# Output projection block order, opening matmuls of the first projection, and the mLSTM gate-row spread in float32r

A Trainium2 kernel in raw Bass, reviewed for correctness before it was run.

## The reference

~~~python
import math
import jax, jax.numpy as jnp
from jax import lax
import numpy as np
D_MODEL = 2048
BATCH = 1
SEQ = 256
DEPTH = 2
CHUNK = 64
QBLOCK = 128
N_MIXERS = 2
N_SB_LAYERS = (DEPTH + 1) // 2
N_ML_LAYERS = DEPTH // 2
EPS = 1e-6
SB_HEADS = 16
SB_HEAD_DIM = D_MODEL // SB_HEADS
SB_WIDTH = SB_HEADS * SB_HEAD_DIM
ML_HEADS = 8
ML_QK_DIM = (D_MODEL // 2) // ML_HEADS
ML_V_DIM = D_MODEL // ML_HEADS
ML_QK_WIDTH = ML_HEADS * ML_QK_DIM
ML_V_WIDTH = ML_HEADS * ML_V_DIM
ML_IN_WIDTH = 2 * ML_QK_WIDTH + 2 * ML_V_WIDTH + 2 * ML_HEADS
N_GROUPS = 4
EXPERTS_PER_GROUP = 8
N_EXPERTS = N_GROUPS * EXPERTS_PER_GROUP
TOP_K = 2
EXPERT_FF = D_MODEL // 8
kernel_name = "hybrid_stickbreaking_mlstm_hmoe"
def rmsnorm(x, g):
    xf = x.astype(jnp.float32)
    y = xf * lax.rsqrt(jnp.mean(xf * xf, axis=-1, keepdims=True) + EPS)
    return (y * g.astype(jnp.float32)).astype(x.dtype)
def stick_breaking_mixer(h, w_in, w_out):
    B, S, _ = h.shape
    qkv = h @ w_in
    q, k, v = jnp.split(qkv, 3, axis=-1)
    to_heads = lambda a: a.reshape(B, S, SB_HEADS, SB_HEAD_DIM).transpose(0, 2, 1, 3).astype(jnp.float32)
    q = to_heads(q) * (SB_HEAD_DIM ** -0.5)
    k, v = to_heads(k), to_heads(v)
    outs = []
    for blk in range(S // QBLOCK):
        t0 = blk * QBLOCK
        kn = t0 + QBLOCK
        qb, kb, vb = q[:, :, t0:kn], k[:, :, :kn], v[:, :, :kn]
        z = jnp.einsum('bhqd,bhkd->bhqk', qb, kb)
        t_idx = t0 + jnp.arange(QBLOCK)[:, None]
        s_idx = jnp.arange(kn)[None, :]
        mask = s_idx < t_idx
        log_1m = jnp.where(mask, jax.nn.log_sigmoid(-z), 0.0)
        suffix = lax.cumsum(log_1m, axis=3, reverse=True) - log_1m
        A = jnp.where(mask, jnp.exp(jax.nn.log_sigmoid(z) + suffix), 0.0)
        outs.append(jnp.einsum('bhqk,bhkd->bhqd', A, vb))
    o = jnp.concatenate(outs, axis=2)
    o = o.transpose(0, 2, 1, 3).reshape(B, S, SB_WIDTH).astype(h.dtype)
    return o @ w_out
def _mlstm_chunk_step(carry, inp):
    C, n, m = carry
    qc, kc, vc, ic, fc = inp
    L = qc.shape[2]
    b = jnp.cumsum(fc, axis=-1)
    bL = b[..., -1]
    causal = jnp.tril(jnp.ones((L, L), dtype=bool))
    D = b[..., :, None] - b[..., None, :] + ic[..., None, :]
    D = jnp.where(causal, D, -1e30)
    m_inter = b + m[..., None]
    m_t = jnp.maximum(m_inter, jnp.max(D, axis=-1))
    W = jnp.einsum('bhtd,bhsd->bhts', qc, kc) * jnp.where(causal, jnp.exp(D - m_t[..., None]), 0.0)
    inter = jnp.exp(m_inter - m_t)
    num = inter[..., None] * jnp.einsum('bhtd,bhde->bhte', qc, C) + jnp.einsum('bhts,bhse->bhte', W, vc)
    den = inter * jnp.einsum('bhtd,bhd->bht', qc, n) + jnp.sum(W, axis=-1)
    h = num / jnp.maximum(jnp.abs(den), jnp.exp(-m_t))[..., None]
    key_log = bL[..., None] - b + ic
    m_new = jnp.maximum(bL + m, jnp.max(key_log, axis=-1))
    decay = jnp.exp(key_log - m_new[..., None])
    carry_scale = jnp.exp(bL + m - m_new)
    C_new = carry_scale[..., None, None] * C + jnp.einsum('bhs,bhsd,bhse->bhde', decay, kc, vc)
    n_new = carry_scale[..., None] * n + jnp.einsum('bhs,bhsd->bhd', decay, kc)
    return (C_new, n_new, m_new), h
def mlstm_mixer(h, w_in, b_i, b_f, g_head, w_out):
    B, S, _ = h.shape
    NC = S // CHUNK
    proj = (h @ w_in).astype(jnp.float32)
    q, k, v, o, i_raw, f_raw = jnp.split(
        proj, np.cumsum([ML_QK_WIDTH, ML_QK_WIDTH, ML_V_WIDTH, ML_V_WIDTH, ML_HEADS]).tolist(), axis=-1)
    i_log = i_raw + b_i.astype(jnp.float32)
    f_log = jax.nn.log_sigmoid(f_raw + b_f.astype(jnp.float32))
    def chunked(a, d):
        return a.reshape(B, NC, CHUNK, ML_HEADS, d).transpose(1, 0, 3, 2, 4)
    qc = chunked(q, ML_QK_DIM) * (ML_QK_DIM ** -0.5)
    kc = chunked(k, ML_QK_DIM)
    vc = chunked(v, ML_V_DIM)
    ic = i_log.reshape(B, NC, CHUNK, ML_HEADS).transpose(1, 0, 3, 2)
    fc = f_log.reshape(B, NC, CHUNK, ML_HEADS).transpose(1, 0, 3, 2)
    init = (jnp.zeros((B, ML_HEADS, ML_QK_DIM, ML_V_DIM), jnp.float32),
            jnp.zeros((B, ML_HEADS, ML_QK_DIM), jnp.float32),
            jnp.zeros((B, ML_HEADS), jnp.float32))
    _, hs = lax.scan(_mlstm_chunk_step, init, (qc, kc, vc, ic, fc))
    hs = hs.transpose(1, 0, 3, 2, 4).reshape(B, S, ML_HEADS, ML_V_DIM)
    hs = hs * lax.rsqrt(jnp.mean(hs * hs, axis=-1, keepdims=True) + EPS)
    hs = hs.reshape(B, S, ML_V_WIDTH) * g_head.astype(jnp.float32)
    out = (jax.nn.sigmoid(o) * hs).astype(h.dtype)
    return out @ w_out
def hierarchical_moe(h, w_group, b_group, w_expert, b_expert, w1, w3, w2):
    B, S, D = h.shape
    t = h.reshape(B * S, D)
    g_logits = (t @ w_group + b_group).astype(jnp.float32)
    p_group = jax.nn.softmax(g_logits, axis=-1)
    g_sel = jnp.argmax(g_logits, axis=-1)
    p_sel = jnp.take_along_axis(p_group, g_sel[:, None], axis=-1)
    e_logits = (t @ w_expert + b_expert).astype(jnp.float32).reshape(-1, N_GROUPS, EXPERTS_PER_GROUP)
    e_sel = jnp.take_along_axis(e_logits, g_sel[:, None, None], axis=1)[:, 0]
    top_v, top_i = lax.top_k(e_sel, TOP_K)
    w = jax.nn.softmax(top_v, axis=-1) * p_sel
    e_idx = g_sel[:, None] * EXPERTS_PER_GROUP + top_i
    gates = jnp.sum(jax.nn.one_hot(e_idx, N_EXPERTS, dtype=jnp.float32) * w[..., None], axis=1)
    hid = jax.nn.silu(jnp.einsum('td,edf->tef', t, w1)) * jnp.einsum('td,edf->tef', t, w3)
    hid = hid * gates[..., None].astype(hid.dtype)
    out = jnp.einsum('tef,efd->td', hid, w2)
    return out.reshape(B, S, D)
def setup_inputs(seed: int = 0) -> dict:
    key = jax.random.key(seed)
    ks = jax.random.split(key, 20)
    f32 = jnp.float32
    nrm = lambda k, shape, scale: jax.random.normal(k, shape, f32) * scale
    x = nrm(ks[0], (BATCH, SEQ, D_MODEL), 1.0)
    norm_mix = 1.0 + nrm(ks[1], (DEPTH, D_MODEL), 0.01)
    norm_ffn = 1.0 + nrm(ks[2], (DEPTH, D_MODEL), 0.01)
    norm_final = 1.0 + nrm(ks[3], (D_MODEL,), 0.01)
    sb_w_in = nrm(ks[4], (N_SB_LAYERS, D_MODEL, 3 * SB_WIDTH), D_MODEL ** -0.5)
    sb_w_out = nrm(ks[5], (N_SB_LAYERS, SB_WIDTH, D_MODEL), SB_WIDTH ** -0.5)
    ml_w_in = nrm(ks[6], (N_ML_LAYERS, D_MODEL, ML_IN_WIDTH), D_MODEL ** -0.5)
    ml_b_i = nrm(ks[7], (N_ML_LAYERS, ML_HEADS), 0.1)
    ml_b_f = jnp.linspace(3.0, 6.0, ML_HEADS, dtype=f32)[None, :] + nrm(ks[8], (N_ML_LAYERS, ML_HEADS), 0.1)
    ml_g_head = 1.0 + nrm(ks[9], (N_ML_LAYERS, ML_V_WIDTH), 0.01)
    ml_w_out = nrm(ks[10], (N_ML_LAYERS, ML_V_WIDTH, D_MODEL), ML_V_WIDTH ** -0.5)
    moe_w_group = nrm(ks[11], (DEPTH, D_MODEL, N_GROUPS), D_MODEL ** -0.5)
    moe_b_group = nrm(ks[12], (DEPTH, N_GROUPS), 0.01)
    moe_w_expert = nrm(ks[13], (DEPTH, D_MODEL, N_EXPERTS), D_MODEL ** -0.5)
    moe_b_expert = nrm(ks[14], (DEPTH, N_EXPERTS), 0.01)
    moe_w1 = nrm(ks[15], (DEPTH, N_EXPERTS, D_MODEL, EXPERT_FF), D_MODEL ** -0.5)
    moe_w3 = nrm(ks[16], (DEPTH, N_EXPERTS, D_MODEL, EXPERT_FF), D_MODEL ** -0.5)
    moe_w2 = nrm(ks[17], (DEPTH, N_EXPERTS, EXPERT_FF, D_MODEL), EXPERT_FF ** -0.5)
    return {"x": x, "norm_mix": norm_mix, "norm_ffn": norm_ffn, "norm_final": norm_final,
            "sb_w_in": sb_w_in, "sb_w_out": sb_w_out,
            "ml_w_in": ml_w_in, "ml_b_i": ml_b_i, "ml_b_f": ml_b_f, "ml_g_head": ml_g_head,
            "ml_w_out": ml_w_out,
            "moe_w_group": moe_w_group, "moe_b_group": moe_b_group,
            "moe_w_expert": moe_w_expert, "moe_b_expert": moe_b_expert,
            "moe_w1": moe_w1, "moe_w3": moe_w3, "moe_w2": moe_w2}
def reference(x, norm_mix, norm_ffn, norm_final, sb_w_in, sb_w_out,
              ml_w_in, ml_b_i, ml_b_f, ml_g_head, ml_w_out,
              moe_w_group, moe_b_group, moe_w_expert, moe_b_expert, moe_w1, moe_w3, moe_w2):
    for i in range(DEPTH):
        h = rmsnorm(x, norm_mix[i])
        j = i // N_MIXERS
        if i % N_MIXERS == 0:
            x = x + stick_breaking_mixer(h, sb_w_in[j], sb_w_out[j])
        else:
            x = x + mlstm_mixer(h, ml_w_in[j], ml_b_i[j], ml_b_f[j], ml_g_head[j], ml_w_out[j])
        h = rmsnorm(x, norm_ffn[i])
        x = x + hierarchical_moe(h, moe_w_group[i], moe_b_group[i], moe_w_expert[i], moe_b_expert[i],
                                 moe_w1[i], moe_w3[i], moe_w2[i])
    return rmsnorm(x, norm_final)
_drawn_inputs = setup_inputs
def setup_inputs(seed=0):
    import zlib
    import numpy as np
    out = dict(_drawn_inputs(seed))
    spreads = {}
    factors = {'norm_final': 34.599,
     'ml_b_i': 64.0,
     'ml_g_head': 13.208,
     'moe_b_group': 2.768,
     'moe_b_expert': 2.706}
    for name, (base, spread) in spreads.items():
        noise = np.random.default_rng([zlib.crc32(name.encode()), seed]).standard_normal(out[name].shape)
        drawn = base * np.exp(spread * noise) if base else spread * noise
        out[name] = __import__('jax').numpy.asarray(drawn.astype(out[name].dtype))
    for name, factor in factors.items():
        out[name] = (out[name] * factor).astype(out[name].dtype)
    return out
~~~

## The kernel before

This version passed the check below.

Parts that the change does not touch are left out, as marked.

~~~python
from contextlib import ExitStack
import numpy as np
import concourse.bass as bass
from concourse import mybir
F32 = mybir.dt.float32
F32R = mybir.dt.float32r
I32 = mybir.dt.int32
ALU = mybir.AluOpType
ACT = mybir.ActivationFunctionType
AX = mybir.AxisListType.X
P = 128
D = 2048
T = 256
TB = T // P
KT = D // P
EPS = 1e-6
SB_HEADS, SB_DH = 16, 128
ML_HEADS, ML_DQ, ML_DV = 8, 128, 256
GROUPS, PER_GROUP = 4, 8
EXPERTS = GROUPS * PER_GROUP
FF = D // 8
ROUTER = GROUPS + EXPERTS
CAP = 32
QUAD = P // CAP
NQUAD = EXPERTS // QUAD
HILO = 3
SLOT = 2048
EARLY = {2: 17, 3: 20, 4: 4}
AT_ATTENDED = {10: 21, 11: 1, 12: 2, 13: 3, 14: 5}
COLS = 512
CSLOT = 4
TRI = 384
CLAMP = 40.0
LARGEST = 1e38
SBG = 4
MLG = 2
NGROUP = 4
GATE_M = 5 * ML_HEADS
ROUTER_PARTS = ((0, 6), (6, 11), (11, 16))
LAYER_LOADS = 2 * len(ROUTER_PARTS) + 2
SMALL_LOADS = 4 + 2 * (KT // 4) + 4
XC = D // COLS
BANKS = ["T0", "T1", "A0", "A1", "G0", "G1", "S0", "S1"]
ARENA = 5920
RAW = 3
RING = 17
PLACES = 22
FIRST_PLACES = [21, 20, 11, 12, 15, 16, 4, 7, 0, 1, 5, 8, 3, 6, 9, 10, 2, 13, 17, 18, 14, 19, 11, 12]
SECOND_PLACES = [20, 4, 7, 15, 0, 1, 5, 8, 3, 6, 9, 10, 17, 18, 13, 14, 2, 19, 11, 12, 15, 20, 4, 7]
LAST_PLACES = 2 * [0, 1, 5, 8, 6, 9, 7, 10, 3, 15, 20, 4]
MIDDLE_PLACES = [0, 8, 1, 9, 17, 10, 18, 11, 2, 12, 3, 13, 4, 6, 5, 7, 14, 15, 19, 20, 12, 13, 2, 3]
MIDDLE_STARTS = [j for j in range(6 * QUAD) if (j % 4 < 2 if j < 4 * QUAD else j % 2 == 0)]
MIDDLE_LOADS = [MIDDLE_PLACES[j] for j in MIDDLE_STARTS]
NMIDDLE = NQUAD - 3
PLACES_OF = (FIRST_PLACES, SECOND_PLACES, MIDDLE_PLACES, LAST_PLACES)
MIX_SLOTS = 12 * NGROUP + 16
LAST_PARTS = ((0, 512), (512, 512), (1024, 512), (1536, 256), (1792, 256))
PART_OF_UNIT = (0, 0, 1, 1, 2, 2, 3, 4)
LAST_SLOTS = ((16, 17), (18, 19), (20, 21), (22,), (23,))
OUT_PIECES = [(0, slice(0, D // 4)), (0, slice(D // 4, D // 2)), (0, slice(D // 2, D)),
              (1, slice(0, D // 2)), (1, slice(D // 2, D))]
OUT_ORDER = [(0, 0), (0, 1), (0, 2), (1, 0), (1, 1), (1, 2), (0, 3), (1, 3),
             (2, 0), (2, 1), (2, 2), (2, 3), (3, 2), (3, 3), (3, 0), (3, 1)]
FIRST_BLOCK, LAST_BLOCK = (0, 0, 0, 2), (3, 3, 3, 1)
SB_STEPS = [(2, "score", 0), (6, "score", 1), (14, "suffix", 0), (18, "suffix", 1),
            (20, "score", 2), (26, "out", 0), (28, "score", 3), (30, "out", 1),
            (38, "suffix", 2), (42, "suffix", 3), (50, "out", 2), (54, "out", 3),
            (7, "parts", 0), (10, "parts", 1), (25, "parts", 2), (33, "parts", 3)]
FIRST_STEPS = [(1 + n, "squares", n) for n in range(8)] + [(13, "rstd", 0), (27, "row", 0)]
ROUTER_STEPS = [(66, "turn", 0), (74, "turn", 1), (82, "logits", 0), (90, "logits", 1), (104, "turn", 2),
                (114, "logits", 2), (126, "turn one", 0), (129, "logits one", 0), (130, "turn one", 1), (131, "logits one", 1)]
ML_STEPS = [(0, "score", 0), (4, "sigmoid", 0), (8, "score", 1), (12, "num", 0), (20, "gate", 0),
            (27, "num", 1), (29, "sigmoid", 1), (11, "open", 0), (33, "open", 1), (36, "gate", 1), (39, "join", 0), (54, "join", 1)]
QUERY_STEPS = [(17, "query", 0)]
PART_STEPS = [(17 + 16 * n, "part", n) for n in range(4)]
PART_BANKS = "GSGS"
SPLIT_READS = 9 + 7 * (NGROUP - 1)
GATE_STEPS = (FIRST_STEPS + [(34, "gates", 0), (54, "columns", 0)] + [(66 + 3 * n, "spread", n) for n in range(8)])
FIRST_X_STEPS = ([(9 + n if n < XC else 17 + n - XC, "squares", n) for n in range(8)]
                 + [(21, "rstd", 0), (38, "row", 0)])
def schedule(steps, slots, ends, scale=1.0, more=(), split_from=2):
    found = [(8 * (j - 2), 0, "split", j) for j in range(split_from, slots)]
    found += [(int(at * scale), 1 + n / 100, name, k) for n, (at, name, k) in enumerate(steps)]
    found += [(at, 0.5, "chunk", c) for c, at in enumerate(ends)]
    found += [(at, 2, name, k) for at, name, k in more]
    return [(at, name, k) for at, _, name, k in sorted(found)]
TURN_BANKS = (("T0", "T1", "A0", "A1", "S0", "S1", "T0", "T1"), ("T0", "T1", "A0", "A1", "T0", "T1", "S0", "S1"))
GROUP_ENDS = (32, 64, 96)
FIRST_X_ENDS = (40, 64, 96)
OUT_ENDS = (56, 64, 96, 128)
SCHEDULES = {}
for _layer, _steps in ((0, SB_STEPS), (1, ML_STEPS)):
    SCHEDULES[_layer, "first"] = (schedule(GATE_STEPS + QUERY_STEPS, 14, GROUP_ENDS) if _layer else
                                  schedule(FIRST_X_STEPS, 14, FIRST_X_ENDS, split_from=3))
    SCHEDULES[_layer, "group"] = (schedule(_steps + QUERY_STEPS, 14, GROUP_ENDS) if _layer else
                                  [x for x in schedule(_steps, 14, GROUP_ENDS, more=PART_STEPS)
                                   if x[1:] not in (("chunk", 0), ("chunk", 1))])
    SCHEDULES[_layer, "out"] = schedule(_steps, 16, OUT_ENDS, 0.75, ROUTER_STEPS)
def bank_uses():
    total = {b: 0 for b in BANKS}
    first = {}
    def phase(name, **n):
# ... lines 103 to 120 left out
def build(nc, x_in, norm_mix, norm_ffn, norm_final, sb_w_in, sb_w_out, ml_w_in, ml_b_i, ml_b_f,
# ... lines 122 to 125 left out
    with ctx:
# ... lines 127 to 134 left out
        def sem(name):
            return ctx.enter_context(nc.semaphore(name))
        KB = 1024
# ... lines 138 to 198 left out
                return view.rearrange(f"p ({names}) -> p {names}", **sizes) if len(shape) > 1 else view
        rstd_row = arena[:, ARENA - T:]
        diag = arena_three[:, 0:TB * P].rearrange("p (b t) -> p b t", b=TB)
        scale_rows = arena[:, 0:2 * P].rearrange("p (n k) -> p n k", n=2)
        r = Region(arena)
        qT, kT = r(SBG, T), r(SBG, T)
        v_raw = r(TB, COLS)
        neg_at = r.at
        neg_suffix, neg_ones = r(P), r(P)
        neg_suffix_r = at("neg_suffix_r", arena_at + 4 * neg_at, [P, P], F32R)
        neg_ones_r = at("neg_ones_r", arena_at + 4 * (neg_at + P), [P, P], F32R)
        gate_w = r(KT // 4, 2, 4, ML_HEADS)
        squares_at = 4912
        squares = arena[:, squares_at:squares_at + COLS]
        assert r.at <= squares_at
        r = Region(arena_three)
        soft, sp, prob = r(2, TRI), r(2, TRI), r(2, TRI)
        r = Region(arena_three)
        decay = r(ML_HEADS, TRI)
        weights = r(MLG, TRI)
        r = Region(arena)
        v_one, o_exp = r(TB, MLG, ML_DV + 1), r(TB, COLS)
        selector = arena[0:ML_HEADS, TB * MLG * (ML_DV + 1):TB * MLG * (ML_DV + 1) + ML_HEADS * P].rearrange(
            "p (h n) -> p h n", h=ML_HEADS)
        qkT = r(MLG, 2, T)
        at_rows = r.at
        gated = r(MLG, TB, ML_DV)
        hs = r(TB, ML_DV)
        r.at = at_rows + 7 * T
        u_col, m_col = r(TB, ML_HEADS), r(TB, ML_HEADS)
        den, ssq, ms, hrs, hnw = r(TB), r(TB), r(TB), r(TB), r(TB)
        assert r.at <= squares_at
        r.at = at_rows
        g_y, g_clip, g_sp, g_negb, g_u, g_m, g_em = (r(T)[0:ML_HEADS] for _ in range(7))
        r = Region(arena_two)
        disp_g = r(TB, P)
        acc = r(COLS)
        y = r(2, COLS)
        hid = r(QUAD, 2 * CAP)
        r = Region(arena)
        r(SLOT)
        xe = r(KT, P)
        moe_squares = xe[:, 8:12, :].rearrange("p k n -> p (k n)")
        disp, spread = r(TB, QUAD, CAP), r(TB, P)
        ex, sg, t13 = r(2 * CAP), r(2 * CAP), r(2 * CAP)
        over_d, over_g = r(TB, CAP), r(TB, CAP)
        r.at = SLOT + KT * P + 2 * COLS
# ... lines 246 to 254 left out
        psum = {b: ctx.enter_context(nc.psum_tensor(f"psum_{b}", [P, 512], F32)) for b in BANKS}
# ... lines 256 to 291 left out
        softplus_log = sem("softplus_log")
        softplus_full = sem("softplus_full")
        softplus_masked = sem("softplus_masked")
        softplus_hi = sem("softplus_hi")
        softplus_lo = sem("softplus_lo")
        suffix_summed = sem("suffix_summed")
        prob_exp = sem("prob_exp")
        mask_begun = sem("mask_begun")
        prob_masked = sem("prob_masked")
        gate_clip = sem("gate_clip")
        gate_log = sem("gate_log")
        gate_rows = sem("gate_rows")
        gate_exp = sem("gate_exp")
        decay_exp = sem("decay_exp")
        decay_masked = sem("decay_masked")
        ones_set = sem("ones_set")
        query_key_ready = sem("query_key_ready")
        weights_ready = sem("weights_ready")
        head_squares = sem("head_squares")
        gate_clamped = sem("gate_clamped")
        gate_opened = sem("gate_opened")
        head_seed = sem("head_seed")
        gated_ready = sem("gated_ready")
        group_shift = sem("group_shift")
        group_exp = sem("group_exp")
# ... lines 317 to 336 left out
        def chunk_use(layer, i, c, b):
# ... lines 338 to 340 left out
            return i * 3 + (at_ + 1) if c == 2 else at_
        def part_use(i, part, hd):
            bank = f"{PART_BANKS[part]}{hd}"
            at_ = first_use["mix", 0][bank] + part // 2
# ... lines 345 to 354 left out
        def value_parts(layer, i, b):
# ... lines 356 to 360 left out
            return bank, chunk_filled(layer, i, c, b), psum[bank][:, :], v_raw[:, b, :]
        def mix_slot(layer, i, j):
            return i * 12 + (layer * MIX_SLOTS + j)
        def slot_place(j):
            return (j + 2) % RAW
        def split_was_read(layer, i, j):
            if j < 0:
                i, j = i - 1, j + 12
# ... lines 369 to 389 left out
        def split_hi(act, layer, i, j):
# ... lines 391 to 393 left out
            if not (isinstance(i, int) and i == 0 and j < HILO):
                act.wait_ge(*split_was_read(layer, i, j - HILO))
            act.copy(w_hi[:, slot_place(j), :], ring[:, slot_place(j), :]).then_inc(hi_made, 1)
        def split_lo(dve, layer, i, j):
            dve.wait_ge(hi_made, mix_slot(layer, i, j) + 1)
            dve.tensor_tensor(w_lo[:, slot_place(j), :], ring[:, slot_place(j), :], w_hi[:, slot_place(j), :].bitcast(F32),
                              ALU.subtract).then_inc(lo_made, 1)
        def half_slot(tensor, j, half):
            return tensor[:, slot_place(j), half * (SLOT // 2):(half + 1) * (SLOT // 2)]
# ... lines 403 to 405 left out
        def first_slot_hi(act, half):
            act.wait_ge(raw_loaded[0] if half else first_half_loaded, 16)
            act.copy(half_slot(w_hi, 0, half), half_slot(ring, 0, half)).then_inc(hi_made if half else first_half_hi, 1)
        def first_slot_lo(dve, half):
            dve.wait_ge(hi_made if half else first_half_hi, 1)
            half_lo(dve, 0, half).then_inc(lo_made if half else first_half_lo, 1)
        def next_slot_hi(act, half):
            if half == 0:
                act.wait_ge(raw_loaded[0], 16 * (-(-MIX_SLOTS // RAW) + 1))
            act.copy(half_slot(w_hi, 0, half), half_slot(ring, 0, half)).then_inc(hi_made if half else first_half_hi, 1)
        def overflow_passes(eng, layer, expert, after=None):
            eng.wait_ge(extra_ready, layer + 1)
# ... lines 418 to 462 left out
        def _(sp_eng):
            def mix_stream(layer, i, slots=range(12)):
                w = (ml_w_in if layer else sb_w_in)[0].rearrange("(k p) n -> p k n", p=P)
                for j in slots:
# ... lines 467 to 469 left out
                    elif not (isinstance(i, int) and i == 0 and j < RAW):
                        sp_eng.wait_ge(lo_made, mix_slot(layer, i, j) + (1 - RAW))
                    if layer and c == 0:
                        part, k8 = j // 2, 8 * (j % 2)
# ... lines 474 to 483 left out
            def out_stream(layer):
                w = (ml_w_out if layer else sb_w_out)[0].rearrange("(k p) n -> p k n", p=P)
                for j, (c, n) in enumerate(OUT_ORDER):
                    sp_eng.wait_ge(lo_made, mix_slot(layer, NGROUP, j) + (1 - RAW))
                    sp_eng.dma_start(ring[:, slot_place(j), :].rearrange("p (k n) -> p k n", k=4),
                                     w[:, 4 * n:4 * n + 4, c * COLS:(c + 1) * COLS]).then_inc(raw_loaded[j % RAW], 16)
                    if j in EARLY:
                        moe_load(layer, 0, EARLY[j])
                    if j in AT_ATTENDED:
                        sp_eng.wait_ge(filled["T1"], first_use["mix", layer]["T1"] + (3 if layer else 2) * NGROUP)
                        moe_load(layer, 0, AT_ATTENDED[j])
            def up_done(layer, i, q):
# ... lines 496 to 523 left out
                    w = moe_w2[layer].rearrange("e (p k) n -> p e k n", k=2)
                    src = w[:, bass.ds(i * QUAD + e, 1), :, half * D // 2:(half + 1) * D // 2]
                    dst = dst.rearrange("p s (k n) -> p s k n", k=2)
                sp_eng.dma_start(dst, src).then_inc(slot_loaded[n], 16)
            def first_two_quads(layer):
                def load(i, *js):
                    for j in js:
                        moe_load(layer, i, j)
                last = len(OUT_ORDER) - RAW
                for m, j in enumerate((8, 9, 16)):
                    sp_eng.wait_ge(lo_made, mix_slot(layer, NGROUP, last + m) + 1)
                    load(0, j)
                for m, j in enumerate((12, 6, 10)):
                    sp_eng.wait_ge(*split_was_read(layer, NGROUP, last + m))
                    load(0, j, j + 1)
                    if m == 0:
                        load(0, 0, 15)
                sp_eng.wait_ge(*out_filled(layer, 3, 1))
                load(0, 14)
                sp_eng.wait_ge(filled["T0"], first_use["norm_ffn", layer]["T0"] + 1)
                load(0, 18, 19)
                sp_eng.wait_ge(half_read, 3 * layer + 1)
                load(1, 3)
                sp_eng.wait_ge(half_read, 3 * layer + 2)
                load(1, 0)
                sp_eng.wait_ge(half_read, 3 * layer + 3)
                load(1, 4, 5)
                sp_eng.wait_ge(*up_done(layer, 0, 0))
                load(0, 22, 23)
# ... lines 553 to 641 left out
        def _(pool):
# ... lines 643 to 674 left out
            def next_slots_lo():
                pool.wait_ge(first_half_hi, 2)
                half_lo(pool, 0, 0)
                pool.drain().then_inc(next_half_lo, 1)
                pool.wait_ge(hi_made, mix_slot(1, 0, 0) + 1)
                half_lo(pool, 0, 1)
                pool.drain().then_inc(lo_made, 1)
                pool.wait_ge(hi_made, mix_slot(1, 0, 1) + 1)
                half_lo(pool, 1, 1)
                pool.drain().then_inc(pool_lo_made, 1)
            def keep_causal(view, strict):
                pool.affine_select(out=view, in_=view, compare_op=ALU.is_gt if strict else ALU.is_ge,
                                   fill=0.0, base=0, pattern=[[0, 2], [1, P]], channel_multiplier=-1)
                return pool.drain()
            def diagonals(tile):
                return tile.rearrange("p (c n) -> p c n", n=P)[:, 0:3:2, :]
            def sb_group(g):
# ... lines 692 to 697 left out
                        pool.wait_ge(prob_exp, g * SBG + k + 1)
                        pool.sem_inc(mask_begun, 1)
                        keep_causal(diagonals(prob[:, k % 2, :]), True).then_inc(prob_masked, 1)
            with pool.Fori(0, NGROUP) as g:
                sb_group(g)
            next_slots_lo()
            pool.wait_ge(rstd_ready, 3)
            pool.memset(v_one[:, :, :, ML_DV:ML_DV + 1], 1.0)
            pool.memset(selector, 1.0)
            pool.drain()
            pool.affine_select(out=selector, in_=selector, compare_op=ALU.is_equal, fill=0.0, base=0,
                               pattern=[[-1, ML_HEADS], [0, P]], channel_multiplier=1)
            pool.drain().then_inc(ones_set, 1)
            for hd in range(ML_HEADS):
                pool.wait_ge(decay_exp, hd + 1)
                keep_causal(diagonals(decay[:, hd, :]), False).then_inc(decay_masked, 1)
            load_small(1)
        @block.tensor
        def _(pe):
            def claim(b, n):
                if not (isinstance(n, int) and n == 0):
                    pe.wait_ge(emptied[b], n)
            def mm(dst, lhsT, rhs, start, stop):
                return pe.matmul(dst, lhsT, rhs, start=start, stop=stop, skip_group_check=True)
            def turn_tiles(bank, k0):
# ... lines 723 to 726 left out
                last.then_inc(filled[bank], 1)
            def turn_x(layer, units):
                for u in units:
                    if layer == 0:
# ... lines 731 to 802 left out
                pe.wait_ge(gate_exp, 1)
                claim("T1", base["T1"])
                for n, row in enumerate((g_u, g_em)):
                    for b in range(TB):
                        c = (n * TB + b) * ML_HEADS
                        last = pe.transpose(psum["T1"][:, c:c + ML_HEADS], row[:, b * P:(b + 1) * P],
                                            ident[0:ML_HEADS, 0:ML_HEADS])
                last.then_inc(filled["T1"], 1)
            def gates_spread(hd):
                bank = ("A0", "A1")[hd % 2]
                if hd == 0:
                    pe.wait_ge(ones_set, 1)
                claim(bank, first_use["gates", 1][bank] + hd // 2)
                mm(psum[bank][:, 0:T], selector[:, hd, :], g_m, True, True).then_inc(filled[bank], 1)
            def three(dst, rows, b, k, w, first, last_one):
                hi, lo = rows
                t = slice(b * P, (b + 1) * P)
                mm(dst, hi[:, k, t], w_hi[:, w[0], w[1]], first, False)
                mm(dst, hi[:, k, t], w_lo[:, w[0], w[1]], False, False)
                return mm(dst, lo[:, k, t], w_hi[:, w[0], w[1]], False, last_one)
            def three_turned(dst, k, w, first, last_one):
                mm(dst, w_hi[:, w[0], w[1]], xT_hi[:, k, :], first, False)
                mm(dst, w_hi[:, w[0], w[1]], xT_lo[:, k, :], False, False)
                return mm(dst, w_lo[:, w[0], w[1]], xT_hi[:, k, :], False, last_one)
            def project(layer, i, event):
                base = first_use["mix", layer]
                for j in range(12):
                    c = j // CSLOT
                    def begin(n):
                        if j % CSLOT == 0:
                            claim(group_bank(layer, c, n), chunk_use(layer, i, c, n))
                    if isinstance(i, int) and i == 0 and j == 0:
                        pe.wait_ge(next_half_lo if layer else first_half_lo, 1)
                    else:
                        pe.wait_ge(lo_made, mix_slot(layer, i, j) + 1)
                    paired = c == 0 if layer else c < 2 and not (isinstance(i, int) and i == 0)
                    if paired:
                        for hd in range(2):
                            if layer and isinstance(i, int) and i == 0 and j == 0 and hd == 1:
                                turn_x(layer, (6, 7))
                            if layer:
                                bank, use = f"{'GS'[j // 2]}{hd}", chunk_use(1, i, 0, hd) if j // 2 else query_use(i, hd)
                            else:
                                bank, use = part_use(i, j // 2, hd)
                            if j % 2 == 0:
                                claim(bank, use)
                            for kk in range(8):
                                k = (j % 2) * 8 + kk
                                if isinstance(i, int) and i == 0 and j == 0 and hd == 0 and kk == 4:
                                    pe.wait_ge(lo_made, mix_slot(1, 0, 0) + 1)
                                if isinstance(i, int) and i == 0 and j < 2 and hd == 0 and kk % 2 == 0:
                                    wait_turned(layer, (k // 2,))
                                if kk % 2 == 0:
                                    event(8 * j + 4 * hd + kk // 2)
                                part = slice(kk * FF + hd * P, kk * FF + (hd + 1) * P)
                                mm(psum[bank][:, :].rearrange("p (n t) -> p n t", n=2), w_hi[:, slot_place(j), part],
                                   xT_pair[:, :, k, :], k == 0, False)
                                last = mm(psum[bank][:, 0:T], w_lo[:, slot_place(j), part], xT_hi[:, k, :], False, k == KT - 1)
                                if k == KT - 1:
                                    last.then_inc(filled[bank], 1)
                    elif layer == 0 and c < 2:
                        order = [(2 * n + m, kk) for n in range(2) for kk in range(4) for m in range(2)]
                        if isinstance(i, int) and i == 0 and j == 0:
                            order = [(2 * n + m, kk) for kk0 in (0, 2) for n in range(2) for kk in (kk0, kk0 + 1)
                                     for m in range(2)]
                        for hd, kk in order:
                            k = (j % 4) * 4 + kk
                            if isinstance(i, int) and i == 0 and j == 1 and kk == 0 and hd % 2 == 0:
                                turn_x(layer, (4, 5) if hd == 0 else (6, 7))
                            if hd % 2 == 0:
                                if kk == 0:
                                    begin(hd // 2)
                                if isinstance(i, int) and i == 0 and c == 0 and hd == 0 and kk % 2 == 0:
                                    wait_turned(layer, (k // 2,))
                                    if j == 0 and kk == 2:
                                        pe.wait_ge(lo_made, 1)
                                event(8 * j + 4 * (hd // 2) + kk)
                            bank = group_bank(0, c, hd // 2)
                            last = three_turned(psum[bank][:, (hd % 2) * T:(hd % 2 + 1) * T], k,
                                                (slot_place(j), slice(kk * COLS + hd * P, kk * COLS + (hd + 1) * P)),
                                                k == 0 and hd % 2 == 0, k == KT - 1)
                            if k == KT - 1 and hd % 2 == 1:
                                last.then_inc(filled[bank], 1)
                    else:
                        for b in range(TB):
                            begin(b)
                            for kk in range(4):
                                k = (j % 4) * 4 + kk
                                event(8 * j + 4 * b + kk)
                                last = three(psum[group_bank(layer, c, b)][:, :], (xT_hi, xT_lo), b, k,
                                             (slot_place(j), slice(kk * COLS, (kk + 1) * COLS)), k == 0, k == KT - 1)
                                if k == KT - 1:
                                    last.then_inc(filled[group_bank(layer, c, b)], 1)
                    if (j % 2 == 0) if paired else (j % CSLOT != 3):
# ... lines 897 to 924 left out
            def ml_step(g, step, k):
                base = first_use["mix", 1]
                t, a = f"T{k}", f"A{k}"
                if step == "score":
                    if k == 0:
                        pe.wait_ge(query_key_ready, g * MLG + (NGROUP + MLG))
                    claim(a, g + base[a])
                    q, kk = qkT[:, k, 0, :], qkT[:, k, 1, :]
                    mm(psum[a][:, 0:T], kk[:, 0:P], q, True, False)
                    mm(psum[a][:, T:TRI], kk[:, P:T], q[:, P:T], False, True).then_inc(filled[a], 1)
                if step == "num":
                    if k == 0:
                        wait_chunk(1, g, 1)
                    pe.wait_ge(weights_ready, g * MLG + k + 1)
                    claim("T0", g * 3 + base["T0"] + k)
                    claim("T1", g * 3 + base["T1"] + k)
                    w = weights[:, k, :]
                    mm(psum["T0"][:, 0:ML_DV + 1], w[:, 0:P], v_one[:, 0, k, :], True, True).then_inc(filled["T0"], 1)
                    mm(psum["T1"][:, 0:ML_DV + 1], w[:, P:T], v_one[:, 0, k, :], True, False)
                    mm(psum["T1"][:, 0:ML_DV + 1], w[:, T:TRI], v_one[:, 1, k, :], False, True).then_inc(filled["T1"], 1)
                if step == "join":
                    pe.wait_ge(gated_ready, g * MLG + k + 1)
                    claim(t, g * 3 + base[t] + 2)
                    for n in range(2):
# ... lines 949 to 952 left out
            def mix(layer):
# ... lines 954 to 965 left out
                def during(kind, g):
                    def event(m):
                        for at_, name, k in SCHEDULES[layer, kind]:
                            if at_ == m and name in ("turn", "logits", "turn one", "logits one"):
# ... lines 970 to 976 left out
                project_out(layer, during("out", NGROUP - 1))
            def project_out(layer, event):
                base = first_use["out", layer]
                for j, (c, n) in enumerate(OUT_ORDER):
# ... lines 981 to 984 left out
                    if j in (0, 6):
                        for t in ("T0", "T1"):
                            per = 3 if layer else 2
                            pe.wait_ge(emptied[t], first_use["mix", layer][t] + per * (NGROUP if j else NGROUP - 1))
                    pe.wait_ge(lo_made, mix_slot(layer, NGROUP, j) + 1)
                    order = [(kk, b) for kk in range(4) for b in range(TB)]
                    if j == len(OUT_ORDER) - 1:
# ... lines 992 to 1049 left out
            def quad(layer, i, more):
# ... lines 1051 to 1114 left out
                pe.wait_ge(hid_ready, i * QUAD + (layer * EXPERTS + QUAD))
                def down(dc, g, tile, cols):
                    for ft in range(2):
                        for q in range(QUAD):
# ... lines 1119 to 1123 left out
                if not more:
                    def down_part(n):
# ... lines 1126 to 1130 left out
                        ks = SLOT // cols
                        def tile(q, ft):
                            k = 2 * q + ft
                            w = place_view(places_of(i)[LAST_SLOTS[n][k // ks]])[:, 0, :]
# ... lines 1135 to 1264 left out
        def _(act):
# ... lines 1266 to 1351 left out
            def ml_group(kind, g, i):
                base = first_use["mix", 1]
                for _, step, k in SCHEDULES[1, kind]:
# ... lines 1355 to 1386 left out
                    if step == "num":
                        act.wait_ge(head_squares, g * MLG + k + 1)
                        act.activation(hrs, ms, ACT.Ln)
                        act.drain()
# ... lines 1391 to 1554 left out
        def _(dve):
# ... lines 1556 to 1610 left out
            def second_slot_lo(layer):
                dve.wait_ge(pool_lo_made, layer)
                dve.drain().then_inc(lo_made, 1)
            def make_diag():
                for b in range(TB):
# ... lines 1616 to 1629 left out
            def take_chunk(layer, i, c):
# ... lines 1631 to 1634 left out
                elif layer and c == 0:
                    sum_halves([qkT[:, n, 1, :] for n in range(MLG)], [chunk_filled(1, i, 0, n) for n in range(MLG)], "S")
                    for n in range(MLG):
                        dve.tensor_tensor(qkT[:, n, :, :], qkT[:, n, :, :], rstd_row.unsqueeze(1).to_broadcast([P, 2, T]), ALU.mult)
                    dve.drain().then_inc(query_key_ready, MLG)
                elif layer == 0 and c < 2:
                    for n in range(TB):
# ... lines 1642 to 1645 left out
            def sum_halves(dst, ready, banks):
# ... lines 1647 to 1653 left out
                dve.drain()
            def take_part(i, part):
                whole = (qT, kT)[part // 2]
                uses = [part_use(i, part, hd) for hd in range(2)]
# ... lines 1658 to 1712 left out
            def sb_group(kind, g, i):
                base = first_use["mix", 0]
                for _, step, k in SCHEDULES[0, kind]:
                    t, a = f"T{k % 2}", f"A{k % 2}"
                    common_step(0, kind, step, k, i)
                    if step == "chunk":
                        if kind == "first" and k == 2:
# ... lines 1720 to 1724 left out
                            dve.tensor_tensor(gate_lo[:, :], gate_w[:, :, :, :, :].rearrange("p m n k h -> p (m n k h)"),
                                              gate_hi[:, :].bitcast(F32), ALU.subtract).then_inc(gate_lo_made, 1)
                    if step == "score":
                        dve.wait_ge(filled[a], g * 2 + (base[a] + k // 2 + 1))
# ... lines 1729 to 1736 left out
                    if step == "out":
                        dve.wait_ge(out_hi_made, g * SBG + k + 1)
                        at_ = bass.ds(g * SBG + k, 1)
                        dve.tensor_tensor(o_lo[:, at_, :], psum[t][:, 0:T].unsqueeze(1), o_hi[:, at_, :].bitcast(F32),
                                          ALU.subtract).then_inc(emptied[t], 1)
            def ml_group(kind, g, i):
                base = first_use["mix", 1]
                for _, step, k in SCHEDULES[1, kind]:
# ... lines 1745 to 1760 left out
                    if step == "score":
                        dve.wait_ge(filled[a], g + (base[a] + 1))
                        dve.wait_ge(decay_masked, ML_HEADS)
                        dve.scalar_tensor_tensor(out=weights[:, k, :].unsqueeze(1), in0=psum[a][:, 0:TRI].unsqueeze(1),
                                                 scalar=ML_DQ ** -0.5, in1=decay[:, bass.ds(hd, 1), :],
# ... lines 1766 to 1791 left out
                    if step == "gate":
                        dve.wait_ge(head_seed, g * MLG + k + 1)
                        refine(hrs, ms, hnw)
                        dve.wait_ge(gate_opened, g * MLG + k + 1)
                        for b in range(TB):
                            dve.scalar_tensor_tensor(out=gated[:, k, b, :], in0=hs[:, b, :], scalar=hrs[:, b:b + 1],
# ... lines 1798 to 1800 left out
                    if step == "join":
                        dve.wait_ge(out_hi_made, SB_HEADS + g * (2 * MLG) + (2 * k + 2))
                        for n in range(2):
                            at_ = bass.ds((g * MLG + k) * 2 + n, 1)
# ... lines 1805 to 1809 left out
            def gates_early():
# ... lines 1811 to 1813 left out
                dve.tensor_tensor(g_y, pg[0:ML_HEADS, 0:T], row, ALU.mult)
                dve.tensor_copy(g_u, pg[GATE_M - ML_HEADS:GATE_M, 0:T]).then_inc(emptied["T0"], 1)
                dve.drain()
                dve.tensor_scalar(g_y, g_y, gate_b[:, 1:2], -1.0, ALU.add, ALU.mult)
# ... lines 1818 to 1824 left out
                dve.drain()
                dve.tensor_tensor_scan(g_negb, g_y, g_sp, 0.0, ALU.mult, ALU.add)
                dve.drain()
                dve.scalar_tensor_tensor(out=g_u, in0=g_u, scalar=gate_b[:, 0:1], in1=g_negb,
                                         op0=ALU.add, op1=ALU.add)
                dve.drain()
                dve.tensor_tensor_scan(g_m, g_u, g_u, 0.0, ALU.max, ALU.max)
                dve.drain()
                dve.tensor_tensor(g_em, g_negb, g_m, ALU.subtract)
                dve.drain()
                dve.tensor_scalar(g_m, g_m, -1.0, None, ALU.mult)
                dve.drain().then_inc(gate_rows, 1)
            def gates_cols():
                dve.wait_ge(filled["T1"], first_use["gates", 1]["T1"] + 1)
                pg = psum["T1"]
                w = TB * ML_HEADS
                dve.tensor_copy(u_col.rearrange("p b h -> p (b h)"), pg[:, 0:w])
                dve.tensor_copy(m_col.rearrange("p b h -> p (b h)"), pg[:, w:2 * w]).then_inc(emptied["T1"], 1)
            def add_chunk(layer, c):
                for b in range(TB):
                    dve.wait_ge(*out_filled(layer, c, b))
                    bank = f"{'GS'[c % 2]}{b}"
                    xs = x[:, b, c * COLS:(c + 1) * COLS]
                    dve.tensor_tensor(xs, xs, psum[bank][:, :], ALU.add).then_inc(emptied[bank], 1)
            def wide(view, shape):
# ... lines 1850 to 1859 left out
            def route(layer):
# ... lines 1861 to 1890 left out
                dve.tensor_tensor(gcmp, gl, wide(gmax, g4), ALU.is_equal)
                dve.tensor_tensor(gexp, gl, wide(gmax, g4), ALU.subtract).then_inc(group_shift, 1)
                dve.drain()
                counted(s2)
# ... lines 1895 to 2088 left out
            for layer in (0, 1):
                group = ml_group if layer else sb_group
                scaled_lo(layer, range(6, KT // 2) if layer else range(KT // 2))
                if layer:
                    dve.wait_ge(hi_made, mix_slot(1, 0, 1) + 1)
                    half_lo(dve, 1, 0)
                    second_slot_lo(layer)
# ... lines 2096 to 2108 left out
_INS = ["x", "norm_mix", "norm_ffn", "norm_final", "sb_w_in", "sb_w_out", "ml_w_in", "ml_b_i", "ml_b_f",
        "ml_g_head", "ml_w_out", "moe_w_group", "moe_b_group", "moe_w_expert", "moe_b_expert",
        "moe_w1", "moe_w3", "moe_w2"]
def kernel(**inputs):
# ... lines 2113 to 2116 left out
    for name in _INS:
        a = np.ascontiguousarray(inputs[name])
        arrays[f"in_{name}"] = a
        args.append(nc.dram_tensor(f"in_{name}", a.shape, mybir.dt.from_np(a.dtype), kind="ExternalInput").ap())
    args.append(nc.dram_tensor("out_x", (1, T, D), F32, kind="ExternalOutput").ap())
# ... lines 2122 to 2125 left out
~~~

## The change

The change lets the PE start the first projection of layer 0 as soon as the rounded halves of the first three weight slots exist. The products with the low halves follow in a second pass over the same PSUM banks. The output projection now finishes head blocks 2 and 3 earlier, so SP can load two MoE weight places sooner, and the router steps move to match. The mLSTM gate row is broadcast with two float32r matmuls over a high and low split instead of one float32 matmul, and the arena is realigned for the new views.

~~~diff
--- before.py
+++ after.py
@@ -59,17 +59,18 @@
 LAST_SLOTS = ((16, 17), (18, 19), (20, 21), (22,), (23,))
 OUT_PIECES = [(0, slice(0, D // 4)), (0, slice(D // 4, D // 2)), (0, slice(D // 2, D)),
               (1, slice(0, D // 2)), (1, slice(D // 2, D))]
 OUT_ORDER = [(0, 0), (0, 1), (0, 2), (1, 0), (1, 1), (1, 2), (0, 3), (1, 3),
-             (2, 0), (2, 1), (2, 2), (2, 3), (3, 2), (3, 3), (3, 0), (3, 1)]
-FIRST_BLOCK, LAST_BLOCK = (0, 0, 0, 2), (3, 3, 3, 1)
+             (2, 2), (2, 3), (3, 2), (3, 3), (2, 0), (2, 1), (3, 0), (3, 1)]
+FIRST_BLOCK, LAST_BLOCK = (0, 0, 2, 2), (3, 3, 1, 1)
+LATE_BLOCKS_READ = 11
 SB_STEPS = [(2, "score", 0), (6, "score", 1), (14, "suffix", 0), (18, "suffix", 1),
             (20, "score", 2), (26, "out", 0), (28, "score", 3), (30, "out", 1),
             (38, "suffix", 2), (42, "suffix", 3), (50, "out", 2), (54, "out", 3),
             (7, "parts", 0), (10, "parts", 1), (25, "parts", 2), (33, "parts", 3)]
 FIRST_STEPS = [(1 + n, "squares", n) for n in range(8)] + [(13, "rstd", 0), (27, "row", 0)]
-ROUTER_STEPS = [(66, "turn", 0), (74, "turn", 1), (82, "logits", 0), (90, "logits", 1), (104, "turn", 2),
-                (114, "logits", 2), (126, "turn one", 0), (129, "logits one", 0), (130, "turn one", 1), (131, "logits one", 1)]
+ROUTER_STEPS = [(66, "turn", 0), (74, "turn", 1), (82, "logits", 0), (90, "logits", 1), (117, "turn", 2),
+                (123, "logits", 2), (126, "turn one", 0), (129, "logits one", 0), (130, "turn one", 1), (131, "logits one", 1)]
 ML_STEPS = [(0, "score", 0), (4, "sigmoid", 0), (8, "score", 1), (12, "num", 0), (20, "gate", 0),
             (27, "num", 1), (29, "sigmoid", 1), (11, "open", 0), (33, "open", 1), (36, "gate", 1), (39, "join", 0), (54, "join", 1)]
 QUERY_STEPS = [(17, "query", 0)]
 PART_STEPS = [(17 + 16 * n, "part", n) for n in range(4)]
@@ -86,9 +87,9 @@
     return [(at, name, k) for at, _, name, k in sorted(found)]
 TURN_BANKS = (("T0", "T1", "A0", "A1", "S0", "S1", "T0", "T1"), ("T0", "T1", "A0", "A1", "T0", "T1", "S0", "S1"))
 GROUP_ENDS = (32, 64, 96)
 FIRST_X_ENDS = (40, 64, 96)
-OUT_ENDS = (56, 64, 96, 128)
+OUT_ENDS = (56, 64, 112, 128)
 SCHEDULES = {}
 for _layer, _steps in ((0, SB_STEPS), (1, ML_STEPS)):
     SCHEDULES[_layer, "first"] = (schedule(GATE_STEPS + QUERY_STEPS, 14, GROUP_ENDS) if _layer else
                                   schedule(FIRST_X_STEPS, 14, FIRST_X_ENDS, split_from=3))
@@ -207,19 +208,21 @@
         neg_suffix, neg_ones = r(P), r(P)
         neg_suffix_r = at("neg_suffix_r", arena_at + 4 * neg_at, [P, P], F32R)
         neg_ones_r = at("neg_ones_r", arena_at + 4 * (neg_at + P), [P, P], F32R)
         gate_w = r(KT // 4, 2, 4, ML_HEADS)
-        squares_at = 4912
+        squares_at = 4920
         squares = arena[:, squares_at:squares_at + COLS]
         assert r.at <= squares_at
         r = Region(arena_three)
         soft, sp, prob = r(2, TRI), r(2, TRI), r(2, TRI)
         r = Region(arena_three)
         decay = r(ML_HEADS, TRI)
         weights = r(MLG, TRI)
         r = Region(arena)
-        v_one, o_exp = r(TB, MLG, ML_DV + 1), r(TB, COLS)
-        selector = arena[0:ML_HEADS, TB * MLG * (ML_DV + 1):TB * MLG * (ML_DV + 1) + ML_HEADS * P].rearrange(
+        v_one = r(TB, MLG, ML_DV + 1)
+        r.at = selector_at = -(-r.at // 8) * 8
+        o_exp = r(TB, COLS)
+        selector = arena[0:ML_HEADS, selector_at:selector_at + ML_HEADS * P].rearrange(
             "p (h n) -> p h n", h=ML_HEADS)
         qkT = r(MLG, 2, T)
         at_rows = r.at
         gated = r(MLG, TB, ML_DV)
@@ -229,8 +232,11 @@
         den, ssq, ms, hrs, hnw = r(TB), r(TB), r(TB), r(TB), r(TB)
         assert r.at <= squares_at
         r.at = at_rows
         g_y, g_clip, g_sp, g_negb, g_u, g_m, g_em = (r(T)[0:ML_HEADS] for _ in range(7))
+        g_hi = at("g_hi", arena_at + 4 * at_rows, [ML_HEADS, T], F32R)
+        g_lo = at("g_lo", arena_at + 4 * (at_rows + T), [ML_HEADS, T], F32R)
+        selector_r = at("selector_r", arena_at + 4 * selector_at, [ML_HEADS, ML_HEADS, P], F32R)
         r = Region(arena_two)
         disp_g = r(TB, P)
         acc = r(COLS)
         y = r(2, COLS)
@@ -300,8 +306,9 @@
         prob_masked = sem("prob_masked")
         gate_clip = sem("gate_clip")
         gate_log = sem("gate_log")
         gate_rows = sem("gate_rows")
+        gate_rows_split = sem("gate_rows_split")
         gate_exp = sem("gate_exp")
         decay_exp = sem("decay_exp")
         decay_masked = sem("decay_masked")
         ones_set = sem("ones_set")
@@ -532,13 +539,14 @@
                 last = len(OUT_ORDER) - RAW
                 for m, j in enumerate((8, 9, 16)):
                     sp_eng.wait_ge(lo_made, mix_slot(layer, NGROUP, last + m) + 1)
                     load(0, j)
+                    if m == 0:
+                        sp_eng.wait_ge(*split_was_read(layer, NGROUP, LATE_BLOCKS_READ))
+                        load(0, 0, 15)
                 for m, j in enumerate((12, 6, 10)):
                     sp_eng.wait_ge(*split_was_read(layer, NGROUP, last + m))
                     load(0, j, j + 1)
-                    if m == 0:
-                        load(0, 0, 15)
                 sp_eng.wait_ge(*out_filled(layer, 3, 1))
                 load(0, 14)
                 sp_eng.wait_ge(filled["T0"], first_use["norm_ffn", layer]["T0"] + 1)
                 load(0, 18, 19)
@@ -706,8 +714,10 @@
             pool.memset(selector, 1.0)
             pool.drain()
             pool.affine_select(out=selector, in_=selector, compare_op=ALU.is_equal, fill=0.0, base=0,
                                pattern=[[-1, ML_HEADS], [0, P]], channel_multiplier=1)
+            pool.drain()
+            pool.tensor_copy(selector_r[:, :, :], selector)
             pool.drain().then_inc(ones_set, 1)
             for hd in range(ML_HEADS):
                 pool.wait_ge(decay_exp, hd + 1)
                 keep_causal(diagonals(decay[:, hd, :]), False).then_inc(decay_masked, 1)
@@ -811,10 +821,12 @@
             def gates_spread(hd):
                 bank = ("A0", "A1")[hd % 2]
                 if hd == 0:
                     pe.wait_ge(ones_set, 1)
+                    pe.wait_ge(gate_rows_split, 1)
                 claim(bank, first_use["gates", 1][bank] + hd // 2)
-                mm(psum[bank][:, 0:T], selector[:, hd, :], g_m, True, True).then_inc(filled[bank], 1)
+                mm(psum[bank][:, 0:T], selector_r[:, hd, :], g_hi[:, :], True, False)
+                mm(psum[bank][:, 0:T], selector_r[:, hd, :], g_lo[:, :], False, True).then_inc(filled[bank], 1)
             def three(dst, rows, b, k, w, first, last_one):
                 hi, lo = rows
                 t = slice(b * P, (b + 1) * P)
                 mm(dst, hi[:, k, t], w_hi[:, w[0], w[1]], first, False)
@@ -830,10 +842,14 @@
                     c = j // CSLOT
                     def begin(n):
                         if j % CSLOT == 0:
                             claim(group_bank(layer, c, n), chunk_use(layer, i, c, n))
-                    if isinstance(i, int) and i == 0 and j == 0:
-                        pe.wait_ge(next_half_lo if layer else first_half_lo, 1)
+                    if layer == 0 and isinstance(i, int) and i == 0 and j == 0:
+                        pe.wait_ge(first_half_hi, 1)
+                    elif layer == 0 and isinstance(i, int) and i == 0 and j < 3:
+                        pe.wait_ge(hi_made, mix_slot(layer, i, j) + 1)
+                    elif isinstance(i, int) and i == 0 and j == 0:
+                        pe.wait_ge(next_half_lo, 1)
                     else:
                         pe.wait_ge(lo_made, mix_slot(layer, i, j) + 1)
                     paired = c == 0 if layer else c < 2 and not (isinstance(i, int) and i == 0)
                     if paired:
@@ -861,28 +877,45 @@
                                 if k == KT - 1:
                                     last.then_inc(filled[bank], 1)
                     elif layer == 0 and c < 2:
                         order = [(2 * n + m, kk) for n in range(2) for kk in range(4) for m in range(2)]
-                        if isinstance(i, int) and i == 0 and j == 0:
-                            order = [(2 * n + m, kk) for kk0 in (0, 2) for n in range(2) for kk in (kk0, kk0 + 1)
-                                     for m in range(2)]
-                        for hd, kk in order:
+                        opening = isinstance(i, int) and i == 0 and j < 3
+                        halves = ((0, 1), (2, 3)) if isinstance(i, int) and i == 0 and j == 0 else (range(4),)
+                        if opening:
+                            order = [(part, 2 * n + m, kk) for kks in halves for part in ("rounded", "rest")
+                                     for n in range(2) for kk in kks for m in range(2)]
+                        else:
+                            order = [("all", hd, kk) for hd, kk in order]
+                        for part, hd, kk in order:
                             k = (j % 4) * 4 + kk
-                            if isinstance(i, int) and i == 0 and j == 1 and kk == 0 and hd % 2 == 0:
-                                turn_x(layer, (4, 5) if hd == 0 else (6, 7))
-                            if hd % 2 == 0:
-                                if kk == 0:
-                                    begin(hd // 2)
-                                if isinstance(i, int) and i == 0 and c == 0 and hd == 0 and kk % 2 == 0:
-                                    wait_turned(layer, (k // 2,))
-                                    if j == 0 and kk == 2:
-                                        pe.wait_ge(lo_made, 1)
-                                event(8 * j + 4 * (hd // 2) + kk)
+                            if part == "rest":
+                                if hd == 0 and kk == 0:
+                                    pe.wait_ge(*((first_half_lo, 1) if j == 0 else (lo_made, mix_slot(layer, i, j) + 1)))
+                                if hd == 0 and kk == 2 and j == 0:
+                                    pe.wait_ge(lo_made, 1)
+                            else:
+                                if isinstance(i, int) and i == 0 and j == 1 and kk == 0 and hd % 2 == 0:
+                                    turn_x(layer, (4, 5) if hd == 0 else (6, 7))
+                                if hd % 2 == 0:
+                                    if kk == 0:
+                                        begin(hd // 2)
+                                    if isinstance(i, int) and i == 0 and c == 0 and hd == 0 and kk % 2 == 0:
+                                        wait_turned(layer, (k // 2,))
+                                        if j == 0 and kk == 2:
+                                            pe.wait_ge(hi_made, 1)
+                                    event(8 * j + 4 * (hd // 2) + kk)
                             bank = group_bank(0, c, hd // 2)
-                            last = three_turned(psum[bank][:, (hd % 2) * T:(hd % 2 + 1) * T], k,
-                                                (slot_place(j), slice(kk * COLS + hd * P, kk * COLS + (hd + 1) * P)),
-                                                k == 0 and hd % 2 == 0, k == KT - 1)
-                            if k == KT - 1 and hd % 2 == 1:
+                            dst = psum[bank][:, (hd % 2) * T:(hd % 2 + 1) * T]
+                            tile = (slot_place(j), slice(kk * COLS + hd * P, kk * COLS + (hd + 1) * P))
+                            begins, ends = k == 0 and hd % 2 == 0, k == KT - 1
+                            if part == "rounded":
+                                mm(dst, w_hi[:, tile[0], tile[1]], xT_hi[:, k, :], begins, False)
+                                mm(dst, w_hi[:, tile[0], tile[1]], xT_lo[:, k, :], False, False)
+                            elif part == "rest":
+                                last = mm(dst, w_lo[:, tile[0], tile[1]], xT_hi[:, k, :], False, ends)
+                            else:
+                                last = three_turned(dst, k, tile, begins, ends)
+                            if ends and hd % 2 == 1:
                                 last.then_inc(filled[bank], 1)
                     else:
                         for b in range(TB):
                             begin(b)
@@ -1833,8 +1866,12 @@
                 dve.tensor_tensor(g_em, g_negb, g_m, ALU.subtract)
                 dve.drain()
                 dve.tensor_scalar(g_m, g_m, -1.0, None, ALU.mult)
                 dve.drain().then_inc(gate_rows, 1)
+                dve.tensor_copy(g_hi[:, :], g_m)
+                dve.drain()
+                dve.tensor_tensor(g_lo[:, :], g_m, g_hi[:, :].bitcast(F32), ALU.subtract)
+                dve.drain().then_inc(gate_rows_split, 1)
             def gates_cols():
                 dve.wait_ge(filled["T1"], first_use["gates", 1]["T1"] + 1)
                 pg = psum["T1"]
                 w = TB * ML_HEADS
~~~

## The check

The check is the build for the chip, then a run in the instruction-level simulator with its race detector on. The run must end, and the outputs must be finite and agree with the reference within bounds. The ways it can end:

A. it passes
B. a data race: two accesses to the same memory (SBUF, PSUM or DRAM) that nothing orders, a PSUM bank conflict among them
C. a semaphore race: a wait that different increments can meet, or an increment or clear that is not ordered with a wait and can change what the wait sees
D. deadlock or hang: instructions wait on each other for ever, whether the build finds the cycle, the simulator stops, or the run times out
E. NaN or inf turns up in an output or on the way
F. wrong values: finite, but they differ from the reference by more than the check allows
G. a read of memory that was never written or still holds another tile's data, or an access out of bounds
H. the build refuses the kernel: no space, an operand or instruction that the hardware rules do not allow, or a check of the builder such as low-precision accumulation
I. the chip stops the program with an error

## The review, before the run

**Opening slots, layer 0, group 0, j < 3.** The wait at the top drops from the low half to the high half: `first_half_hi >= 1` for j=0, `hi_made >= j+1` for j=1 and 2.
- For j=0 the order is rounded kk 0,1, then rest kk 0,1, then rounded kk 2,3, then rest kk 2,3.
- Rest kk 0 waits `first_half_lo`. Rounded kk 2 waits `hi_made, 1`. Rest kk 2 waits `lo_made, 1`. Each wait sits on hd 0, the first entry of its pass.
- For j=1 and 2 the rest pass waits `lo_made >= j+1`.
- No wait is stronger or earlier than before, since lo implies hi. No new cycle can form, and `turn_x` still runs in j=1.

**PSUM flags.** `begins` is true only for k=0 with even hd, and the rest pass does not use it, so each bank is opened once. The odd head then finds clear bits and overwrites. This is the accumulate rule on the Trainium skill's "PSUM — Partial Sum Buffer" page. `ends` needs k=15, which is j=3 and uses the "all" path, so `filled` is still raised once per bank. `last` is the final rest matmul, so the slot-read increment still covers w_hi and w_lo.

**Output order.** The first blocks for c = 0..3 are 0, 0, 2, 2 and the last are 3, 3, 1, 1, matching the constants. The last (2,·) entry is j=13, so the chunk ends at 112.
- Non-final slots are j = 0–5, 8–11, 12 and 14. That is 12 read increments, the same as before, so layer 1's base stays.
- c=3 now opens at j=10 and needs the S banks that chunk 1 (64) empties. DVE reaches that add before splits 11 to 15.
- Split 15 needs slot 12 read. Slot 12 does not need chunk 2's add, so putting chunk 2 after split 15 on DVE and ACT is not circular.
- The wait for the last head group at `j in (0, 6)` still precedes the first n=3 block.

**Router.** Turn 2 at 117 follows chunk 2 at 112. Logits 2 at 123 precedes turn one at 126. Relative order among the router steps is unchanged. Odd event numbers do fire, because scaled steps such as 13 and 19 already rely on them.

**Early MoE loads.** Indices 0 and 15 go to places 21 and 10. They formerly waited for slot 13, the old (3,3). They now wait for slot 11, the new (3,3), after which blocks 2 and 3 have no reader. Place 9 still waits for `out_filled(layer, 3, 1)`. Places 3 to 8 still wait for their own slots 13, 14 and 15.

**Gate spread.** `g_hi` and `g_lo` reuse `g_y` and `g_clip`, whose visible last use is before or at the scan into `g_negb`. DVE drains before the copy, between copy and subtract, and before `gate_rows_split`. PE waits for that and for `ones_set`.
- `gated` later covers these rows. Its first write follows `decay_masked >= ML_HEADS`, hence all eight spreads.
- Pool drains between select and the in-place float32r copy; 0 and 1 are exact.
- `o_exp` overwrites the selector only after chunk 2, which follows the spreads in PE order.
- The first matmul starts the group and the second adds. High plus low keeps nearly full fp32 precision.

**Arena.** v_one ends at 1028 and the selector is at 1032. o_exp ends at 2056, qkT at 3080, the rows at 4872 and the small columns at 4914, below 4920. Byte offsets 4128 and 12320 are multiples of 32. `squares` ends at 5432, below `rstd_row` at 5664.

**Least trust.** The unseen body of `split_was_read` must derive its counts from OUT_ORDER and LAST_BLOCK rather than from fixed positions. Also unseen is what places 10 and 21 alias, and what lies at arena 5424–5432. The old wait on slot 13 agrees exactly with blocks 2 and 3 being the only constraint, and the separate constants suggest a generic count.

A 85%, B 6%, C 1%, D 3%, E 0.5%, F 1.5%, G 1%, H 2%, I 0%.

Forecast: A

## The result

The version passed the check. It also gave the right result on a Trainium2 chip.

## Which parts matter

Each of these was run through the same check:

- the change without its part at lines 710 to 816 (from `pool.drain().then_inc(ones_set, 1)`) of the kernel before: passed the check
- the change without its part at lines 834 to 1837 (from `if isinstance(i, int) and i == 0 and j == 0:`) of the kernel before: deadlocked ("DeadlockException: Deadlock detected! / simulate(): machine quiescent with 11 timeline(s) still parked — deadlock: /   core 0 I-1004: parked on SemWait { wait: SyncWait { sync_type: semaphore, id: 191, ant_name: Some("decay_exp"), wait_mode: sem_ge_imm, wait_value: Some(1), wait_reg: None }, receive_overhead_ns: 35 }")

## Why

**Opening slots of the first projection.** For layer 0, group 0, j = 0 to 2, the PE now starts on `w_hi` alone and leaves `w_lo` to a "rest" pass.
- For j = 0, rounded kk 0 and 1 wait for `pe.wait_ge(first_half_hi, 1)`. These are columns 0 to 1023, exactly half 0 of the slot.
- Rounded kk 2 waits for `hi_made, 1`, which `first_slot_hi` raises for half 1. The rest passes wait for `first_half_lo` and then `lo_made, 1`.
- For j = 1 and 2 the pairs are `hi_made` and `lo_made` at `mix_slot(layer, i, j) + 1`.

A rest pass without its wait would have read `w_lo` with no wait shown that orders the read after its writer.

**PSUM flags and the read count.** `begins` needs k == 0 and an even hd, so each bank is opened once, by a rounded matmul. The odd head then overwrites, because the opening matmul cleared the bank's bits. Reopening in the rest pass would have cleared bits over unfinished sums.

`ends` needs k = 15, so j = 3, which takes the "all" path, and `filled` is raised once per bank. Every two-pass order ends in a rest matmul, so `last` is the slot's final use.

**Output order and early loads.** Blocks 2 and 3 are read at j = 2, 6, 5, 7, 8, 9, 10 and 11. After slot 11 nothing reads them, which is what `LATE_BLOCKS_READ = 11` says.
- The old order reached the same point at slot 13. A value of 9 would let SP load the two places before (3,3) is read. (3,2), slot 10, is already read by then, because SP's wait for `lo_made` of slot 13 needs split 13, which waits for slot 10's read.
- `LAST_BLOCK` makes j = 6, 7, 13 and 15 final, so twelve slots are non-final, as before.
- (2,1) is j = 13, hence the 112 in `OUT_ENDS`.
- DVE adds chunk 1 at 64, after split 10. Slot 10 opens c = 3 on the S banks, and split 10 waits for the read of slot 7, not of slot 10, so that claim closes no cycle.

**Gate rows.** `g_hi` and `g_lo` lie on `g_y` and `g_clip`. DVE drains, copies, drains, subtracts and drains before `gate_rows_split`. PE waits for that and for `ones_set`, which Pool now raises after the drained copy into `selector_r`.

Two runs bear on this.
- Without the Pool copy and the float32r matmuls, PE used `selector` and `g_m` again, and the check passed. That conversion is therefore not needed for the result.
- Without the part that holds the projection changes and the DVE split, the run deadlocked.

In the deadlocked run, PE's `pe.wait_ge(gate_rows_split, 1)` stands before the first spread matmul, and its only printed increment, on DVE, was gone. The printed wait for `decay_exp` with value 1 matches Pool's `pool.wait_ge(decay_exp, hd + 1)` with hd = 0, which comes after Pool raises `ones_set`. So this is a lost signal carried downstream, not a cycle. The raiser of `decay_exp` is in lines left out, so the link from PE to it is the likely reading rather than a shown one. The old projection code is not the cause by itself, since the kernel before passed with it.

**Arena.** Rounding the selector up from 1028 to 1032 moves the small columns' end from 4910 to 4914. With `squares_at` left at 4912, `assert r.at <= squares_at` would have stopped the build. At 4920 it holds, and `squares` ends at 5432, below `rstd_row` at 5664.

**Not settled.** Neither the two-pass opening nor the new output order was run alone, and the slips named here were not run. The removed part that deadlocked held two separate edits. The body of `split_was_read` and what the MoE places overlay are not shown; for them there is the pass and the chip result.

## On a chip

A simulator pass leaves open whether the PSUM accumulate bits on silicon behave as the simulator has them; the Trainium skill's PSUM page says that a wrongly cleared bit raises no error and that only a comparison with a reference catches it. Here this version gave the right result on a Trainium2 chip.

## The review in hindsight

The forecast of A was right. The deciding steps were the wait-by-wait trace of the opening slots ("Each wait sits on hd 0, the first entry of its pass"), the count of twelve non-final slots, and the finding that slot 11 is the new (3,3).

The review also named the order "PE waits for that and for `ones_set`". The deadlocked run is consistent with that wait being live and with DVE as its only source.

One sentence answers for cycles and not for races: "No wait is stronger or earlier than before" holds, since the wait at the top is weaker and the wait for the low half comes later. The order of the `w_lo` reads comes from that second wait, in the rest pass. The bullets around it say this correctly. The doubts about `split_was_read` and the aliased places were fairly marked as unseen.

## What to carry to other kernels

When work is split so that one half starts on a weaker wait, check that the other half still carries the strong wait, that the later pass does not reopen a PSUM bank over unfinished sums, that each bank's `filled` is raised once across both passes, and that the last instruction issued raises the "read" count. When a new wait is added, find its increment on the other engine: here a run without the part that held the increment deadlocked, and the printed line named a different semaphore. After a reordering, recount which step is the last reader of each buffer and move every constant that encodes it.
